# A change to a kernel

A Trainium2 kernel in raw Bass. Each change is traced through the code before it is run; then its result is given, and at the end why.

## The inputs

From the reference program:

~~~python
D_MODEL = 1024
BATCH = 1
SEQ = 256
DEPTH = 1
HEAD_DIM = 64
RMS_EPS = 1e-6
NEG_INF = -1e30
ATTN_SCALE = HEAD_DIM ** -0.5
POOL_WIDTH = 512
POOL_GROUPS = 4
POOL_GROUP_DIM = POOL_WIDTH // POOL_GROUPS
POOL_WINDOWS = (2, 4, 8, 16)
SWA_Q_HEADS = 8
SWA_KV_HEADS = 2
SWA_GROUP = SWA_Q_HEADS // SWA_KV_HEADS
SWA_WINDOW = 128
SWA_BLOCK = 128
SWA_WIDTH = SWA_Q_HEADS * HEAD_DIM
SWA_KV_WIDTH = SWA_KV_HEADS * HEAD_DIM
MOBA_HEADS = 8
MOBA_BLOCK = 256
MOBA_TOPK = 3
MOBA_Q_CHUNK = 64
MOBA_WIDTH = MOBA_HEADS * HEAD_DIM
N_BRANCH = 3
IN_SIZES = (POOL_WIDTH, POOL_WIDTH,
            SWA_WIDTH, SWA_KV_WIDTH, SWA_KV_WIDTH, SWA_WIDTH,
            MOBA_WIDTH, MOBA_WIDTH, MOBA_WIDTH, MOBA_WIDTH,
            N_BRANCH * D_MODEL)
IN_WIDTH = sum(IN_SIZES)
DEPTH_2 = 2
CHUNK = 64
LEFT_CHUNKS = 8
BAND_CHUNKS = LEFT_CHUNKS + 1
BAND = BAND_CHUNKS * CHUNK
MIX_WIDTH = D_MODEL
RWKV_WIDTH = MIX_WIDTH // 2
ATT_WIDTH = MIX_WIDTH - RWKV_WIDTH
DECAY_LORA = 64
def setup_inputs(seed=0):
    out = dict(first_inputs(seed))
    for name, value in second_inputs(seed + 1).items():
        if name != "x":
            out[name + "_2"] = value
    return out
def setup_inputs(seed=0):
    import zlib
    import numpy as np
    out = dict(_drawn_inputs(seed))
    spreads = {}
    factors = {'sink_logits': 8.0,
     'l0_a0_2': 3.565,
     'l0_k_k_2': 4.249,
     'l0_lnx_b_2': 6.618,
     'l1_pw1_b_2': 6.966,
     'l1_dw_b_2': 3.564,
     'l1_ln_b_2': 7.48,
     'l1_pw2_b_2': 4.721}
    for name, (base, spread) in spreads.items():
        noise = np.random.default_rng([zlib.crc32(name.encode()), seed]).standard_normal(out[name].shape)
        drawn = base * np.exp(spread * noise) if base else spread * noise
        out[name] = __import__('jax').numpy.asarray(drawn.astype(out[name].dtype))
    for name, factor in factors.items():
        out[name] = (out[name] * factor).astype(out[name].dtype)
    return out
~~~

## The kernel

This version passes the check below. Parts that the changes do not touch are left out, as marked.

~~~python
from contextlib import ExitStack
import math
import numpy as np
import concourse.bass as bass
from concourse import mybir
F32 = mybir.dt.float32
F32R = mybir.dt.float32r
ALU = mybir.AluOpType
ACT = mybir.ActivationFunctionType
AX_X = mybir.AxisListType.X
P = 128
T = 256
NT = T // P
DM = 1024
KC = DM // P
HD = 64
# ... lines 17 to 25 left out
SHIFTS = 4
TAP_GROUPS = 8
# ... lines 28 to 84 left out
        self.units, self.uses, self.count, self.done = [], {}, [0] * 8, {}
        self.turn = 0
    def use(self, name, bank=None):
        if bank is None:
            bank = self.turn
            self.turn ^= 1
        assert name not in self.uses
        self.uses[name] = (bank, self.count[bank])
        self.count[bank] += 1
        return name
# ... lines 95 to 97 left out
def plan():
# ... lines 99 to 107 left out
        for b, bank in enumerate(banks):
# ... lines 109 to 166 left out
    for pair in range(2):
# ... lines 168 to 201 left out
                    for b in range(4):
                        s.use(f"dn{tag}_{b}", 4 + b)
                s.unit("D", down, 256 * (i - 1), 0, f"dn{tag}_3" if i == FF_STEPS else None)
    ffn("f0", "l0_ffn_up_2", "l0_ffn_down_2")
    norm("n4")
    for i in range(4):
# ... lines 208 to 214 stand in the diff
RW_ORDER = (6, 2, 3, 0, 1, 4, 5)
DOWN = {"f0": "l0_ffn_down_2", "f1": "l1_ffn_down_2"}
UP = {"f0": "l0_ffn_up_2", "f1": "l1_ffn_up_2"}
GAIN = {"n0": "norm_g", "n2": "l0_norm_mix_2", "f0": "l0_norm_ffn_2", "n4": "l1_norm_mix_2",
        "f1": "l1_norm_ffn_2"}
def build(nc, A, consts_d, ext_d, out_d):
# ... lines 221 to 225 left out
    def mat(name):
        a = A[name]
        return a[0] if len(a.shape) == 3 else a
    def vec(name):
        a = A[name]
        return a[0] if len(a.shape) == 2 else a
    ctx = ExitStack()
    with ctx:
        def sb(name, shape, dt=F32):
            return ctx.enter_context(nc.sbuf_tensor(name, shape, dt))
        sems = {}
        def E(name):
            if name not in sems:
                sems[name] = ctx.enter_context(nc.semaphore(name))
            return sems[name]
# ... lines 241 to 247 left out
        xn = sb("xn", [P, NT, DM])
# ... lines 249 to 257 left out
        with ExitStack() as split_ctx:
            xh = split_ctx.enter_context(nc.sbuf_tensor("xh", [P, KC, T], F32R))
            xl = split_ctx.enter_context(nc.sbuf_tensor("xl", [P, KC, T], F32R))
        over = sb("over", [P, 2 * KC * T])
        NSLOT = 13
        arena = sb("arena", [P, NSLOT * 1024])
        banks = ctx.enter_context(nc.psum_tensor("banks", [P, 8, 512], F32))
# ... lines 265 to 270 left out
        def slot(n, count=1):
            return arena[:, n * 1024:(n + count) * 1024]
        def oslot(n, count=1):
            return over[:, n * 1024:(n + count) * 1024]
        def chunks(ap):
            return ap.rearrange("p (c t) -> p c t", t=T)
        def tiles(ap):
            return ap.rearrange("p (s n) -> p s n", s=NT)
        def vcol(name, i=0):
            return vt[:, VROW[name] + i:VROW[name] + i + 1]
        MS = small[:, 0:2]
        SS = small[:, 116:120]
        RSTD, RSQ, MHALF, NMAX = small[:, 2:4], small[:, 4:6], small[:, 6:8], small[:, 8:24]
        DEN, ES = small[:, 24:40], small[:, 40:56]
        HSCALE, EPSG, EPSL = small[:, 72:76], small[:, 76:77], small[:, 77:78]
# ... lines 286 to 288 left out
        hln = small[:, 56:72]
# ... lines 290 to 320 left out
        LD, aT, gT = (ap.rearrange("p c t -> p (c t)") for ap in (ytmp[:, :, :], extra_t[:, :, :], chunks(slot(6))))
        kk, rk, Lc, Pprev = spare(1, 8), spare(0, 8), spare(1, 0), spare(0, 0)
        Pc, Pinv, bonus = slot(9), LD, oslot(3)
        aTil, bTil, kTil, rTil = Pprev, kk, slot(1), slot(0)
        bHat, kHat = rk, Lc
        Bn, Kn, Vn = tiles(slot(3)), tiles(slot(10)), tiles(slot(11))
        Z = oslot(0, 2).rearrange("p (w s h d) -> p w s h d", w=2, s=NT, h=8)
        An = Z[:, 0, :, :, :].rearrange("p s h d -> p s (h d)")
        tset = [[half for pair in places for half in (pair[:, 0:512], pair[:, 512:1024])]
                for places in ((slot(2), kHat, bHat), (slot(9), oslot(2), extra_t.rearrange("p i n -> p (i n)")))]
        WT = chunks(slot(2))
        def products(g):
            return slot((7, 9, 8, 12)[g])
        def S(c):
            place = extra_t if c < 4 else over[:, 2048:3072].rearrange("p (i n) -> p i n", i=2)
            return place[:, (c % 4) // 2, (c % 2) * 256:(c % 2) * 256 + 256]
        SA = tiles(slot(4))
        YT = chunks(LD)
        centred, ysq = chunks(spare(0, 8)), chunks(spare(1, 8))
# ... lines 340 to 347 stand in the diff
            return arena[:, at:at + 8 * UCOLS].rearrange("p (j q t) -> p j q t", j=2, q=4)
        def tap_blocks(i):
            return yover[:, (i % 2) * 2048:(i % 2) * 2048 + 2048].rearrange("p (g b m) -> p g b m", g=TAP_GROUPS, m=32)
        filled = [E(f"filled{b}") for b in range(8)]
        emptied = [E(f"emptied{b}") for b in range(8)]
        def bank(name):
            return banks[:, PL.uses[name][0], :]
        def wait_full(eng, name):
            b, n = PL.uses[name]
            eng.wait_ge(filled[b], n + 1)
        def wait_empty(eng, name):
            b, n = PL.uses[name]
            eng.wait_ge(emptied[b], n + 1)
        def full(name):
            return filled[PL.uses[name][0]]
        def empty(name):
            return emptied[PL.uses[name][0]]
# ... lines 365 to 369 left out
        def head_views(a):
            kind, h = divmod(a, 8)
            hp, pair = HD * (h % 2), h // 2
# ... lines 373 to 383 left out
        def _(sp):
            sp.dma_start(cst[:, 0:P], consts_d[:, 0:P]).then_inc(E("ident_loaded"), 16)
            for s in range(NT):
                sp.dma_start(xn[:, s, :], A["x"][0, s * P:(s + 1) * P, :]).then_inc(E(f"x_loaded{s}"), 16)
            for n in range(NU):
# ... lines 389 to 391 left out
                rows, cols = {"TH": (512, 512), "N": (512, 512), "D": (256, 1024)}.get(kind, (1024, 256))
# ... lines 393 to 397 left out
            for n, (s, a, b) in enumerate(OUT_PIECES):
                sp.wait_ge(E("out_ready"), n + 1)
                sp.dma_start(out_d[0, s * P:(s + 1) * P, a:b], xn[:, s, a:b]).then_inc(E("out_stored"), 16)
            sp.wait_ge(E("out_stored"), 16 * len(OUT_PIECES))
        @block.gpsimd
        def _(pool):
            nc.gpsimd.memset(MHALF, -0.5).then_inc(E("pool_consts"), 1)
            nc.gpsimd.memset(EPSG, 64e-5).then_inc(E("pool_consts"), 1)
            nc.gpsimd.memset(EPSL, 1e-5).then_inc(E("pool_consts"), 1)
# ... lines 407 to 427 left out
            pool.dma_start(poolw, A["pool_w"][0].rearrange("g c d -> c g d")).then_inc(E("poolw_loaded"), 16)
# ... lines 429 to 439 left out
            pool.dma_start(extr[:, 0:257], A["l0_rel_bias_2"]).then_inc(E("rel_loaded"), 16)
            pool.wait_ge(E("rel_loaded"), 16)
            nc.gpsimd.tensor_copy(extr[:, 257:384], extr[:, 256:257].broadcast_to([8, 127])).then_inc(E("rel_extended"), 1)
# ... lines 443 to 459 left out
            pool.dma_start(lora[0:64, 0, :], A["l0_w2_2"]).then_inc(E("lora_loaded"), 16)
            pool.dma_start(lora[64:128, 1, :], A["l0_a2_2"]).then_inc(E("lora_loaded"), 16)
            pool.dma_start(lora[:, 2, :], A["l0_g2_2"]).then_inc(E("lora_loaded"), 16)
            wait_empty(pool, "bo0")
            wait_empty(pool, "bo1")
            for c in range(4):
                nc.gpsimd.tensor_scalar(chunks(bonus)[:, c, :], chunks(bonus)[:, c, :], vcol("l0_lnx_b_2", c), None,
                                        ALU.add).then_inc(E("bonus_shifted"), 1)
# ... lines 468 to 472 left out
            for c in range(4):
                nc.gpsimd.tensor_scalar(chunks(gT)[:, c, :], chunks(gT)[:, c, :], vcol("l0_lnx_w_2", c), None,
                                        ALU.mult).then_inc(E("gates_folded"), 1)
            rows_rstd()
            for c in range(8):
# ... lines 478 to 483 stand in the diff
                for q in range(4):
                    for r in range(SHIFTS):
# ... lines 486 to 494 stand in the diff
        @block.scalar
        def _(act):
            chain = [0]
            unit = [0]
            ysplit = [0]
            def mark(ins):
                chain[0] += 1
                ins.then_inc(E("act_steps"), 1)
            def sync():
                act.wait_ge(E("act_steps"), chain[0])
            def split(u):
# ... lines 506 to 510 left out
                nc.scalar.activation(wh[:, u % WBUFS, :], raw[:, u % RAWS, :], ACT.Copy).then_inc(E("hi_split"), 1)
# ... lines 512 to 514 left out
            def copy_out(dst, name, cols=512, scale=1.0):
# ... lines 516 to 519 left out
                nc.scalar.activation(dst, src, ACT.Copy, scale=scale).then_inc(empty(name), 1)
            def squares(residual=None, gain=False):
# ... lines 522 to 537 left out
            def split_norm(tag):
                for q in range(4):
                    wait_full(act, f"{tag}_t{q}")
                    for i in range(2):
                        k = 2 * q + i
                        nc.scalar.activation(xh[:, k, :], bank(f"{tag}_t{q}")[:, i * T:(i + 1) * T], ACT.Copy,
                                             scale=vcol(GAIN[tag], k)).then_inc(E("norm_hi"), 1)
            def silu_tanh(name, k):
# ... lines 546 to 548 left out
                nc.scalar.activation(thb[:, k % 2, 0:512], bank(name), ACT.Tanh, scale=0.5).then_inc(E("silu_tanh"), 1)
# ... lines 550 to 565 left out
            def heads_step(s, n):
                pair = s // 2
                if s % 2 == 0 and s:
                    for a in (2 * pair - 2, 2 * pair - 1):
# ... lines 570 to 572 left out
                        nc.scalar.activation(ptb[:, a % 2, :], bank(f"pt{a}")[:, 0:384], ACT.Copy).then_inc(empty(f"pt{a}"), 1)
# ... lines 574 to 580 left out
            def heads_moved(s, base, n):
                pair = (base + s) // 2
                if s % 2 == 0 and s:
                    for a in (2 * pair - 2, 2 * pair - 1):
                        wait_full(act, f"pt{a}")
                        wait_full(act, f"o{a // 2 - 1}")
                        nc.scalar.activation(ptb[:, a % 2, :], bank(f"pt{a}")[:, 0:384], ACT.Copy).then_inc(empty(f"pt{a}"), 1)
                elif s > 1:
                    wait_full(act, f"o{pair - 1}")
# ... lines 590 to 607 left out
            nc.scalar.activation(vt[:, 8:NVROWS], bank("vec1")[:, 256 + 8:256 + NVROWS], ACT.Copy)\
                .then_inc(empty("vec1"), 1)
# ... lines 610 to 619 left out
            nc.scalar.activation(omu, vt[:, b:b + 14], ACT.Copy, scale=-1.0, bias=1.0).then_inc(E("vec_cols_ready"), 1)
# ... lines 621 to 689 left out
            for n, u in enumerate(RW_ORDER):
# ... lines 691 to 702 left out
                elif n == 1:
                    for tag, dst, bias in (("z", LD, HW0), ("a", aT, HA0)):
                        for i in range(2):
                            wait_full(act, f"{tag}{i}")
                            for j in range(2):
# ... lines 708 to 710 left out
                                if j:
                                    ins.then_inc(empty(f"{tag}{i}"), 1)
# ... lines 713 to 716 left out
                elif n == 2:
# ... lines 718 to 722 left out
                    nc.scalar.activation(rk, kk, ACT.Square).then_inc(E("kk_squares"), 1)
                elif n == 3:
                    wait_full(act, "kn")
                    nc.scalar.activation(rk[:, 0:T], bank("kn")[:, 0:T], ACT.Sqrt).then_inc(empty("kn"), 1)
                elif n == 5:
                    act.wait_ge(E("prev_log"), 1)
                    nc.scalar.activation(Pc, Lc, ACT.Exp).then_inc(E("decay_exps"), 1)
                    nc.scalar.activation(Pinv, Lc, ACT.Exp, scale=-1.0).then_inc(E("decay_exps"), 1)
# ... lines 731 to 750 left out
            for pair in range(2):
                for i, (name, who) in enumerate(INVERSE):
                    for g in (2 * pair, 2 * pair + 1):
# ... lines 754 to 757 left out
                        if name == "AV":
                            wait_full(act, use)
                            tt, par = divmod(g, 2)
                            nc.scalar.activation(Z[:, 1, tt, par::2, :],
                                                 bank(use)[:, 0:256].rearrange("p (h d) -> p h d", h=4), ACT.Copy)\
                                .then_inc(empty(use), 1)
# ... lines 764 to 775 left out
            def group_squares(t):
                wait_empty(act, f"gm{t}")
                nc.scalar.activation(ysq[:, :, half(t)], centred[:, :, half(t)], ACT.Square).then_inc(E("gn_squares"), 1)
            def group_deviation(t):
                wait_full(act, f"gv{t}")
                nc.scalar.activation(group_sd[:, half(t)], bank(f"gv{t}")[:, 0:P], ACT.Sqrt, scale=1.0 / HD, bias=EPSG)\
                    .then_inc(empty(f"gv{t}"), 1)
# ... lines 783 to 788 left out
            for t in range(NT):
                act.wait_ge(E("rwkv_out"), t + 1)
                nc.scalar.activation(yh[:, 0:4, half(t)], centred[:, :, half(t)], ACT.Copy).then_inc(E("rwkv_hi"), 1)
            for _ in range(2):
                next_unit()
            def ffn(tag, k0, residual):
                split_norm(tag)
                squares(residual)
                for i in range(FF_STEPS + 1):
                    if i < FF_STEPS:
# ... lines 799 to 804 left out
                        nc.scalar.activation(ytmp[:, k % 2, :], bank(name), ACT.Relu).then_inc(empty(name), 1)
# ... lines 806 to 808 left out
                        nc.scalar.activation(yh[:, 2 * (i % 3):2 * (i % 3) + 2, :], chunks(ytmp[:, k % 2, :]),
                                             ACT.Square).then_inc(E("hidden_hi"), 1)
# ... lines 811 to 815 left out
            def taps_out(i):
                wait_full(act, f"taps{i}")
                for j in range(2):
                    c = 2 * i + j
                    nc.scalar.activation(acc[:, c, :], bank(f"taps{i}")[:, j * T:(j + 1) * T], ACT.Identity, scale=0.5,
                                         bias=vcol("l1_dw_b_2", c)).then_inc(empty(f"taps{i}") if j else E("convolved"), 1)
            for i in range(4):
                next_unit()
                if i == 3:
                    taps_out(0)
                if i:
                    act.wait_ge(E("glu"), i)
                for tag, dst, fn, scale, bias in (("pa", ytmp, ACT.Identity, 1.0, lambda c: vcol("l1_pw1_b_2", c)),
                                                  ("pb", thb, ACT.Tanh, 0.5, lambda c: hb[:, c:c + 1])):
                    if tag == "pb":
                        next_unit()
                    wait_full(act, f"{tag}{i}")
                    for j in range(2):
                        ins = nc.scalar.activation(dst[:, 0, j * T:(j + 1) * T], bank(f"{tag}{i}")[:, j * T:(j + 1) * T],
                                                   fn, scale=scale, bias=bias(2 * i + j))
                        if j:
# ... lines 837 to 864 stand in the diff
            squares("dnf1")
        @block.vector
        def _(dve):
            chain = [0]
            unit = [0]
            ysplit = [0]
            def mark(ins):
                chain[0] += 1
                ins.then_inc(E("dve_steps"), 1)
                return chain[0]
            def sync(n=None):
                dve.wait_ge(E("dve_steps"), n or chain[0])
            def split(u):
# ... lines 878 to 882 left out
                nc.vector.tensor_tensor(wl[:, u % WBUFS, :], raw[:, u % RAWS, :], wh[:, u % WBUFS, :].bitcast(F32),
                                        ALU.subtract).then_inc(E("lo_split"), 1)
# ... lines 885 to 918 left out
            def split_norm(tag, qs=range(4)):
                for q in qs:
                    xsplits[0] += 2
                    dve.wait_ge(E("norm_hi"), xsplits[0])
                    for i in range(2):
# ... lines 924 to 927 left out
                        if i:
                            ins.then_inc(empty(f"{tag}_t{q}"), 1)
                        else:
                            mark(ins)
            def silu(name, k):
                dve.wait_ge(E("silu_tanh"), k + 1)
                nc.vector.scalar_tensor_tensor(out=sz[k // 2][:, 2 * (k % 2):2 * (k % 2) + 2, :],
                                               in0=chunks(thb[:, k % 2, 0:512]), scalar=1.0, in1=chunks(bank(name)),
                                               op0=ALU.add, op1=ALU.mult).then_inc(empty(name), 1)
            def split_y(chunk, n):
# ... lines 938 to 940 left out
                nc.vector.tensor_tensor(yl[:, chunk:chunk + n, :], chunks(ytmp[:, k % 2, 0:n * T]),
                                        yh[:, chunk:chunk + n, :].bitcast(F32), ALU.subtract).then_inc(E("y_lo"), 1)
            def scores(a):
# ... lines 944 to 949 left out
                if a < 16:
                    mask = const("mask_swa" if a < 8 else "mask_causal")
                    nc.vector.scalar_tensor_tensor(out=buf, in0=src[:, 0:384], scalar=SCALE, in1=mask, op0=ALU.mult,
                                                   op1=ALU.add).then_inc(empty(f"sc{a}"), 1)
                else:
# ... lines 955 to 957 left out
                    nc.vector.scalar_tensor_tensor(out=buf[:, P:384], in0=src[:, P:384], scalar=SCALE,
                                                   in1=b[:, T - 1::-1], op0=ALU.mult, op1=ALU.add)\
                        .then_inc(empty(f"sc{a}"), 1)
# ... lines 961 to 982 left out
            def heads_out(s, base):
                pair = (base + s) // 2 - 1
                if base == 0:
                    k = ysplit[0]
                    wait_full(dve, f"o{pair}")
                    nc.vector.scalar_tensor_tensor(out=ytmp[:, k % 2, 0:T], in0=bank(f"o{pair}")[:, 0:T], scalar=0.5,
                                                   in1=sz[1 + pair // 4][:, pair % 4, :], op0=ALU.mult, op1=ALU.mult)\
                        .then_inc(empty(f"o{pair}"), 1)
# ... lines 991 to 1229 left out
            for pair in range(2):
                for i, (name, who) in enumerate(INVERSE):
                    for g in (2 * pair, 2 * pair + 1):
# ... lines 1233 to 1254 left out
                        elif name == "ZZ":
                            tt, par = divmod(g, 2)
                            wait_empty(dve, f"Z1_{g}")
                            nc.vector.tensor_tensor(Z[:, :, tt, par::2, :].rearrange("p w h d -> p h w d"),
                                                    bank(use).rearrange("p (h w d) -> p h w d", h=4, w=2),
                                                    ts[0].rearrange("p (h w d) -> p h w d", h=4, w=2), ALU.add)\
                                .then_inc(empty(use), 1)
                    if name == "GD":
                        for g in (2 * pair, 2 * pair + 1):
# ... lines 1264 to 1266 left out
                            nc.vector.tensor_tensor(four(ts[4]), four(ts[0]), idb, ALU.add).then_inc(E("series_begun"), 1)
# ... lines 1268 to 1275 left out
            for c in range(NCH):
# ... lines 1277 to 1284 left out
                for par in range(2):
                    use = f"sa{'eo'[par]}{c}"
                    wait_full(dve, use)
                    nc.vector.tensor_tensor(heads_of(SA[pb:pb + C, tt, :])[:, par::2, :], heads_of(bank(use)[pb:pb + C, 0:T]),
                                            Z[pb:pb + C, 1, tt, par::2, :], ALU.add).then_inc(empty(use), 1)
                upto = const("upinc32").rearrange("p (o t) -> p o t", o=1).broadcast_to([P, 2, P])
                for par in range(2):
# ... lines 1292 to 1294 left out
                    nc.vector.tensor_tensor(products(2 * tt + par)[:, at:at + T].rearrange("p (h t) -> p h t", h=2),
                                            bank(use)[:, 0:T].rearrange("p (h t) -> p h t", h=2), upto, ALU.mult)\
                        .then_inc(empty(use), 1)
                if c < NCH - 1:
                    wait_full(dve, f"st{c}")
                    sync()
                    nc.vector.tensor_tensor(S(c + 1), bank(f"st{c}")[:, 0:T], decayed, ALU.add).then_inc(empty(f"st{c}"), 1)
            def half(ap, t):
                return chunks(ap)[:, :, t * P:(t + 1) * P]
            def centre(t):
                wait_full(dve, f"gm{t}")
                wait_empty(dve, f"y{t}")
                nc.vector.scalar_tensor_tensor(out=centred[:, :, t * P:(t + 1) * P], in0=bank(f"gm{t}").rearrange("p (c t) -> p c t", c=4),
                                               scalar=-1.0 / HD, in1=half(LD, t), op0=ALU.mult, op1=ALU.add)\
                    .then_inc(empty(f"gm{t}"), 1)
# ... lines 1310 to 1313 left out
            def normalize(t):
# ... lines 1315 to 1317 left out
                nc.vector.tensor_tensor(y, y, bank(f"gv_b{t}").rearrange("p (c t) -> p c t", c=4), ALU.mult)\
                    .then_inc(empty(f"gv_b{t}"), 1)
            def gate_and_shift(t):
# ... lines 1321 to 1324 left out
                nc.vector.tensor_tensor(y, y, half(bonus, t), ALU.add).then_inc(E("rwkv_out"), 1)
# ... lines 1326 to 1362 left out
            def ffn_add(tag, s, c):
                name = f"dn{tag}_{2 * s + c}"
                wait_full(dve, name)
                nc.vector.scalar_tensor_tensor(out=xn[:, s, 512 * c:512 * c + 512], in0=bank(name),
                                               scalar=RSQ[:, s:s + 1], in1=xn[:, s, 512 * c:512 * c + 512],
                                               op0=ALU.mult, op1=ALU.add).then_inc(empty(name), 1)
# ... lines 1369 to 1373 left out
            def glu(i):
                wait_empty(dve, f"pa{i}")
                wait_empty(dve, f"pb{i}")
                nc.vector.scalar_tensor_tensor(out=upad[:, 2 * i:2 * i + 2, PAD:PAD + T], in0=chunks(thb[:, 0, 0:512]),
                                               scalar=1.0, in1=chunks(ytmp[:, 0, :]), op0=ALU.add, op1=ALU.mult)\
                    .then_inc(E("glu"), 1)
            def build_taps(i):
                if i >= 2:
                    wait_full(dve, f"taps{i - 2}")
                weights = dwt[:, :].rearrange("p (g b o) -> p g b o", g=TAP_GROUPS, o=1)[:, :, 8 * i:8 * i + 8, :]
                eye = const("eye32").rearrange("p (a b m) -> p a b m", a=1, b=1)
                nc.vector.tensor_tensor(tap_blocks(i), eye.broadcast_to([P, TAP_GROUPS, 8, 32]),
                                        weights.broadcast_to([P, TAP_GROUPS, 8, 32]), ALU.mult)\
                    .then_inc(E("taps_built"), 1)
            for i in range(4):
                next_unit()
# ... lines 1390 to 1431 stand in the diff
            dve.wait_ge(E("gain_loaded"), 32)
            def scale_out(t, a, b):
                nc.vector.scalar_tensor_tensor(out=xn[:, t, a:b], in0=xn[:, t, a:b], scalar=RSTD[:, t:t + 1],
                                               in1=gfin[:, a:b], op0=ALU.mult, op1=ALU.mult).then_inc(E("out_ready"), 1)
            ffn_add("f1", 0, 0), ffn_add("f1", 0, 1)
            mean_squares(0).then_inc(E("mean_square"), 1)
            ffn_add("f1", 1, 0), ffn_add("f1", 1, 1)
            rstd_of(0)
            scale_out(0, 0, DM)
            mean_squares(1).then_inc(E("mean_square"), 1)
            rstd_of(1)
            scale_out(1, 0, DM // 2)
            scale_out(1, DM // 2, DM)
        @block.tensor
        def _(pe):
            mm = nc.tensor.matmul
            seen = [0] * 8
            unit = [0]
            def take(name):
                b, n = PL.uses[name]
                assert n == seen[b], name
                seen[b] += 1
                if n:
                    pe.wait_ge(emptied[b], n)
                return bank(name)
            def give(ins, name):
                ins.then_inc(full(name), 1)
            def wait_chunk(source, k):
# ... lines 1460 to 1466 stand in the diff
                mm(out, hh, mh, start=start, stop=False)
                mm(out, hh, ml, start=False, stop=False)
                return mm(out, hl, mh, start=False, stop=stop)
            def arrived(u):
                assert u == unit[0], (u, unit)
                unit[0] += 1
                pe.wait_ge(E("hi_split"), u + 1)
                pe.wait_ge(E("lo_split"), u + 1)
            def w_views(u, cols):
                return (wh[:, u % WBUFS, :].rearrange("p (j n) -> p j n", n=cols),
                        wl[:, u % WBUFS, :].rearrange("p (j n) -> p j n", n=cols))
            def t_unit(name, source=None, halves=False):
# ... lines 1479 to 1481 left out
                out = take(name)
# ... lines 1483 to 1573 left out
            def heads_step(s, base, n):
                first = (base + s) // 2 * 2
# ... lines 1576 to 1709 left out
            for n, u in enumerate(RW_ORDER):
                t_unit(f"rw{u}", None if n else "n2")
                if n == 1:
                    pe.wait_ge(E("lora_loaded"), 48)
                    pe.wait_ge(E("xw_tanh"), 1)
                    for i in range(2):
                        outs = [take(f"z{i}"), take(f"a{i}")]
                        for j in range(2):
                            c = 2 * i + j
                            last = [mm(out[:, j * T:(j + 1) * T], lora[rows, m, c * P:(c + 1) * P], xwa[rows, :],
# ... lines 1720 to 1832 left out
            def both_parities(one, n=4):
                for p in range(n):
                    last = [one(p, par) for par in range(2)]
# ... lines 1836 to 1933 left out
            def ffn(tag, k0):
                for i in range(FF_STEPS + 1):
# ... lines 1936 to 1944 left out
                    for s in range(NT):
                        for c in range(2):
# ... lines 1947 to 1950 left out
                            for k in range(2):
                                cs, rs = slice(512 * c, 512 * c + 512), slice(s * P, (s + 1) * P)
                                ins = three(banks[:, b, :], yh[:, buf + k, rs], yl[:, buf + k, rs], h[:, k, cs], l[:, k, cs],
                                            j == 0 and k == 0, j == FF_STEPS - 1 and k == 1)
                            if j == FF_STEPS - 1:
                                give(ins, f"dn{tag}_{2 * s + c}")
                    if j < FF_STEPS - 1:
                        ins.then_inc(E("unit_summed"), 1)
            ffn("f0", 0)
            norm_transposes("n4")
# ... lines 1961 to 1998 stand in the diff
def kernel(**inputs):
    import concourse.bacc as bacc
    from concourse.bass_utils import run_bass_kernel_spmd
    nc = bacc.Bacc("TRN2", target_bir_lowering=False, num_devices=1)
    arrays, A = {}, {}
    for name, value in inputs.items():
        a = np.ascontiguousarray(value)
        arrays[f"in_{name}"] = a
        A[name] = nc.dram_tensor(f"in_{name}", a.shape, mybir.dt.from_np(a.dtype), kind="ExternalInput").ap()
# ... lines 2008 to 2011 left out
    build(nc, A, consts_d, ext_d, out_d)
    return run_bass_kernel_spmd(nc, [arrays], core_ids=[0]).results[0]["out"]
~~~

## The check

Each version is built for the chip and then run in the instruction-level simulator with its race detector on. The run must end, and the outputs must be finite and agree with the reference within bounds. A version can fail by a data race, a semaphore race, a deadlock, NaN or inf, wrong values, a read of memory that it has not written, or a refusal by the build. The simulator fills memory that was never written with NaN and refuses most reads of bytes that still belong to an earlier tile.

## Change 1, to the kernel above

~~~diff
--- before.py
+++ after.py
@@ -208,7 +208,8 @@
         s.unit("T", "l1_pw1_2", 0, 256 * i, s.use(f"pa{i}"))
         s.unit("T", "l1_pw1_2", 0, DM + 256 * i, s.use(f"pb{i}"))
         s.use(f"taps{i}", 4 + i)
-    s.use("lnm"), s.use("lnv")
+    s.use("taps3b", 4)
+    s.use("lnc"), s.use("lnm"), s.use("lnv")
     proj_out("pw", "l1_pw2_2")
     ffn("f1", "l1_ffn_up_2", "l1_ffn_down_2")
     return s
@@ -340,8 +341,11 @@
         group_sd = thb[:, 1, 0:T]
         acc = chunks(slot(0, 2))
         upad = arena[:, 2048:2048 + 8 * UCOLS].rearrange("p (c t) -> p c t", t=UCOLS)
-        lnsq = chunks(slot(5, 2))
-        lnsd = slot(7)[:, T:2 * T]
+        lnsq = chunks(slot(8, 2))
+        ln_sums, ln_sq_sums = arena[:, 7424:7936], arena[:, 7936:7936 + T]
+        ln_shift = arena[:, 10240:10240 + T]
+        ln_late = chunks(arena[:, 10496:10496 + 4 * T])
+        lnsd, ln_mean_sq, ln_rest = (arena[:, 11520 + i * T:11520 + (i + 1) * T] for i in range(3))
         pw2b = yover[:, 4096:5120]
         def shifted(i):
             at = 5120 + (i % 3) * 8 * UCOLS
@@ -478,6 +482,9 @@
                 nc.gpsimd.memset(upad[:, c, 0:PAD], 0.0).then_inc(E("pad_zeroed"), 1)
                 nc.gpsimd.memset(upad[:, c, PAD + T:UCOLS], 0.0).then_inc(E("pad_zeroed"), 1)
             for i in range(4):
+                if i == 1:
+                    pool.dma_start(pw2b, bass.AP(tensor=A["l1_pw2_b_2"].tensor, offset=0, ap=[[0, P], [1, DM]]))\
+                        .then_inc(E("pw2b_loaded"), 16)
                 pool.wait_ge(E("glu"), i + 1)
                 if i >= 3:
                     wait_full(pool, f"taps{i - 3}")
@@ -486,9 +493,18 @@
                         pool.dma_start(shifted(i)[32 * r:32 * r + 32, :, q, 0:UCOLS - SHIFTS],
                                        upad[32 * q:32 * q + 32, 2 * i:2 * i + 2, r:r + UCOLS - SHIFTS])\
                             .then_inc(E(f"rows_shifted{i % 3}"), 16)
-            pool.dma_start(pw2b, bass.AP(tensor=A["l1_pw2_b_2"].tensor, offset=0, ap=[[0, P], [1, DM]]))\
-                .then_inc(E("pw2b_loaded"), 16)
-            pool.wait_ge(E("ln_lo"), 4)
+            wait_empty(pool, "lnm")
+            rest2 = ln_rest.rearrange("p (o t) -> p o t", o=1).broadcast_to([P, 2, T])
+            for k in range(2, 4):
+                if k == 2:
+                    wait_empty(pool, "taps2")
+                else:
+                    wait_empty(pool, "taps3"), wait_empty(pool, "taps3b")
+                pool.wait_ge(E("ln_squares"), 3 if k == 2 else 5)
+                wait_full(pool, "lnm")
+                nc.gpsimd.tensor_tensor(acc[:, 2 * k:2 * k + 2, :], acc[:, 2 * k:2 * k + 2, :], rest2, ALU.subtract)\
+                    .then_inc(E("ln_late_centred"), 1)
+            pool.wait_ge(E("ln_lo"), 5)
             pool.dma_start(gfin, bass.AP(tensor=A["final_norm_2"].tensor, offset=0, ap=[[0, P], [1, DM]]))\
                 .then_inc(E("gain_loaded"), 16)
             rows_rstd()
@@ -837,28 +853,48 @@
                             ins.then_inc(empty(f"{tag}{i}"), 1)
                         else:
                             mark(ins)
-            for i in range(1, 4):
-                taps_out(i)
-            for k in range(4):
-                if k == 3:
-                    wait_empty(act, "lnm")
-                else:
-                    act.wait_ge(E("ln_centred"), k + 1)
-                nc.scalar.activation(lnsq[:, 2 * k:2 * k + 2, :], acc[:, 2 * k:2 * k + 2, :], ACT.Square)\
+            taps_out(1)
+            wait_full(act, "lnc")
+            nc.scalar.activation(ln_shift, bank("lnc")[:, 0:T], ACT.Copy, scale=2.0 / DM).then_inc(empty("lnc"), 1)
+            mark(nc.scalar.activation(NMAX[:, 0:1], EPSL, ACT.Sqrt))
+            def ln_square(first, n):
+                nc.scalar.activation(lnsq[:, first:first + n, :], acc[:, first:first + n, :], ACT.Square)\
                     .then_inc(E("ln_squares"), 1)
-            wait_full(act, "lnv")
-            nc.scalar.activation(lnsd, bank("lnv")[:, 0:T], ACT.Sqrt, scale=1.0 / DM, bias=EPSL).then_inc(empty("lnv"), 1)
-            def ln_tanh(k):
-                act.wait_ge(E("ln_divided"), k + 1)
-                for c in (2 * k, 2 * k + 1):
-                    nc.scalar.activation(lnsq[:, c, :], acc[:, c, :], ACT.Tanh, scale=hln[:, c:c + 1],
-                                         bias=hln[:, 8 + c:9 + c]).then_inc(E("ln_tanh"), 1)
-            def ln_hi(k):
-                act.wait_ge(E("ln_silu"), k + 1)
-                nc.scalar.activation(xh[:, 2 * k:2 * k + 2, :], lnsq[:, 2 * k:2 * k + 2, :], ACT.Copy, scale=0.5)\
+            for k in range(2):
+                act.wait_ge(E("ln_centred"), k + 1)
+                ln_square(2 * k, 2)
+            wait_empty(act, "taps2")
+            ln_square(4, 2)
+            wait_empty(act, "taps3")
+            ln_square(6, 1)
+            wait_empty(act, "taps3b")
+            ln_square(7, 1)
+            wait_full(act, "lnm")
+            nc.scalar.activation(ln_rest, bank("lnm")[:, 0:T], ACT.Copy, scale=1.0 / DM).then_inc(empty("lnm"), 1)
+            wait_empty(act, "lnm")
+            nc.scalar.activation(ln_mean_sq, ln_rest, ACT.Square).then_inc(E("ln_mean_sq"), 1)
+            wait_empty(act, "lnv")
+            nc.scalar.activation(lnsd, lnsd, ACT.Sqrt, bias=EPSL).then_inc(E("ln_deviation"), 1)
+            def ln_tanh(c):
+                act.wait_ge(E("ln_divided"), c // 2 + 1)
+                nc.scalar.activation(lnsq[:, c, :], acc[:, c, :], ACT.Tanh, scale=hln[:, c:c + 1],
+                                     bias=hln[:, 8 + c:9 + c]).then_inc(E("ln_tanh"), 1)
+            def ln_affine(c):
+                act.wait_ge(E("ln_tanh"), c + 1)
+                nc.scalar.activation(acc[:, c, :], acc[:, c, :], ACT.Identity, scale=vcol("l1_ln_w_2", c),
+                                     bias=vcol("l1_ln_b_2", c)).then_inc(E("ln_affine"), 1)
+            def ln_hi(n, first, count):
+                act.wait_ge(E("ln_silu"), n + 1)
+                nc.scalar.activation(xh[:, first:first + count, :], lnsq[:, first:first + count, :], ACT.Copy, scale=0.5)\
                     .then_inc(E("ln_hi"), 1)
-            ln_tanh(0), ln_tanh(1), ln_hi(0), ln_hi(1)
-            ln_tanh(2), ln_tanh(3), ln_hi(2), ln_hi(3)
+            ln_tanh(0), ln_tanh(1)
+            ln_hi(0, 0, 1), ln_hi(1, 1, 1)
+            ln_tanh(2), ln_tanh(3), ln_affine(2), ln_affine(3)
+            ln_hi(2, 2, 2)
+            ln_tanh(4), ln_tanh(5), ln_affine(4), ln_affine(5)
+            ln_hi(3, 4, 2)
+            ln_tanh(6), ln_tanh(7), ln_affine(6), ln_affine(7)
+            ln_hi(4, 6, 2)
             for _ in range(4):
                 next_unit()
             ffn("f1", FF_STEPS, "pw")
@@ -1390,42 +1426,94 @@
                 next_unit()
                 glu(i)
                 build_taps(i)
-            wait_full(dve, "lnm")
             def on_pairs(col):
                 return col.rearrange("p (o t) -> p o t", o=1).broadcast_to([P, 2, T])
-            for k in range(4):
-                ins = nc.vector.scalar_tensor_tensor(out=acc[:, 2 * k:2 * k + 2, :], in0=on_pairs(bank("lnm")[:, 0:T]),
-                                                     scalar=-1.0 / DM, in1=acc[:, 2 * k:2 * k + 2, :], op0=ALU.mult,
-                                                     op1=ALU.add)
-                ins.then_inc(empty("lnm") if k == 3 else E("ln_centred"), 1)
-            wait_empty(dve, "lnv")
-            dve.wait_ge(E("ln_centred"), 3)
+            def pair(k):
+                return acc[:, 2 * k:2 * k + 2, :]
+            def two_halves(ap):
+                mark(nc.vector.tensor_tensor(ap[:, 0:T], ap[:, 0:T], ap[:, T:2 * T], ALU.add))
+            dve.wait_ge(E("pw2b_loaded"), 16)
+            for s in range(NT):
+                mark(nc.vector.tensor_tensor(xn[:, s, :], xn[:, s, :], pw2b, ALU.add))
+            wait_empty(dve, "taps0"), wait_empty(dve, "taps1")
+            wait_full(dve, "taps1")
+            mark(nc.vector.tensor_tensor(chunks(ln_sums), pair(0), pair(1), ALU.add))
+            sync()
+            nc.vector.tensor_tensor(ln_sums[:, 0:T], ln_sums[:, 0:T], ln_sums[:, T:2 * T], ALU.add).then_inc(E("ln_early_sum"), 1)
+            wait_empty(dve, "lnc")
+            for k in range(2):
+                nc.vector.tensor_tensor(pair(k), pair(k), on_pairs(ln_shift), ALU.subtract).then_inc(E("ln_centred"), 1)
+            wait_full(dve, "taps2")
+            for c in range(4):
+                ins = nc.vector.tensor_scalar(ln_late[:, c, :], ln_shift, vcol("l1_dw_b_2", 4 + c), None, ALU.subtract)
+                mark(ins)
+            sync()
+            def late_out(use, first, n):
+                wait_full(dve, use)
+                nc.vector.scalar_tensor_tensor(out=acc[:, first:first + n, :], in0=chunks(bank(use)[:, 0:n * T]), scalar=0.5,
+                                               in1=ln_late[:, first - 4:first - 4 + n, :], op0=ALU.mult, op1=ALU.subtract)\
+                    .then_inc(empty(use), 1)
+            late_out("taps2", 4, 2)
+            wait_empty(dve, "taps2")
+            nc.vector.tensor_tensor(ln_sums[:, T:2 * T], acc[:, 4, :], acc[:, 5, :], ALU.add).then_inc(E("ln_late_sum"), 1)
+            sq_sums = lnsq[:, 0:2, :]
+            for k in (1, 2):
+                dve.wait_ge(E("ln_squares"), k + 1)
+                if k == 2:
+                    sync()
+                mark(nc.vector.tensor_tensor(sq_sums, sq_sums, lnsq[:, 2 * k:2 * k + 2, :], ALU.add))
+            sync()
+            nc.vector.tensor_tensor(ln_sq_sums, lnsq[:, 0, :], lnsq[:, 1, :], ALU.add).then_inc(E("ln_square_sum"), 1)
+            late_out("taps3", 6, 1)
+            late_out("taps3b", 7, 1)
+            def centre(k):
+                nc.vector.tensor_tensor(pair(k), pair(k), on_pairs(ln_rest), ALU.subtract).then_inc(E("ln_centred"), 1)
             wait_empty(dve, "lnm")
+            dve.wait_ge(E("ln_squares"), 2)
+            centre(0)
+            wait_full(dve, "lnv")
+            dve.wait_ge(E("ln_mean_sq"), 1)
+            nc.vector.scalar_tensor_tensor(out=lnsd, in0=bank("lnv")[:, 0:T], scalar=1.0 / DM, in1=ln_mean_sq, op0=ALU.mult,
+                                           op1=ALU.subtract).then_inc(empty("lnv"), 1)
+            centre(1)
+            dve.wait_ge(E("ln_deviation"), 1)
             mark(nc.vector.reciprocal(lnsd, lnsd))
             sync()
             def ln_divide(k):
-                nc.vector.tensor_tensor(acc[:, 2 * k:2 * k + 2, :], acc[:, 2 * k:2 * k + 2, :], on_pairs(lnsd), ALU.mult)\
-                    .then_inc(E("ln_divided"), 1)
-            def ln_silu(k):
-                dve.wait_ge(E("ln_tanh"), 2 * k + 2)
-                for c in (2 * k, 2 * k + 1):
-                    mark(nc.vector.tensor_scalar(acc[:, c, :], acc[:, c, :], vcol("l1_ln_w_2", c), vcol("l1_ln_b_2", c),
-                                                 ALU.mult, ALU.add))
-                sync()
-                nc.vector.scalar_tensor_tensor(out=lnsq[:, 2 * k:2 * k + 2, :], in0=lnsq[:, 2 * k:2 * k + 2, :], scalar=1.0,
-                                               in1=acc[:, 2 * k:2 * k + 2, :], op0=ALU.add, op1=ALU.mult)\
+                if k < 2:
+                    dve.wait_ge(E("ln_centred"), k + 3)
+                else:
+                    dve.wait_ge(E("ln_late_centred"), k - 1)
+                nc.vector.tensor_tensor(pair(k), pair(k), on_pairs(lnsd), ALU.mult).then_inc(E("ln_divided"), 1)
+            def ln_affine(c):
+                dve.wait_ge(E("ln_tanh"), c + 1)
+                mark(nc.vector.tensor_scalar(acc[:, c, :], acc[:, c, :], vcol("l1_ln_w_2", c), vcol("l1_ln_b_2", c),
+                                             ALU.mult, ALU.add))
+            def ln_silu(first, n):
+                nc.vector.scalar_tensor_tensor(out=lnsq[:, first:first + n, :], in0=lnsq[:, first:first + n, :], scalar=1.0,
+                                               in1=acc[:, first:first + n, :], op0=ALU.add, op1=ALU.mult)\
                     .then_inc(E("ln_silu"), 1)
-            def ln_lo(k):
-                dve.wait_ge(E("ln_hi"), k + 1)
-                nc.vector.scalar_tensor_tensor(out=xl[:, 2 * k:2 * k + 2, :], in0=lnsq[:, 2 * k:2 * k + 2, :], scalar=0.5,
-                                               in1=xh[:, 2 * k:2 * k + 2, :].bitcast(F32), op0=ALU.mult,
+            def ln_lo(n, first, count):
+                dve.wait_ge(E("ln_hi"), n + 1)
+                nc.vector.scalar_tensor_tensor(out=xl[:, first:first + count, :], in0=lnsq[:, first:first + count, :], scalar=0.5,
+                                               in1=xh[:, first:first + count, :].bitcast(F32), op0=ALU.mult,
                                                op1=ALU.subtract).then_inc(E("ln_lo"), 1)
-            ln_divide(0), ln_divide(1), ln_silu(0), ln_silu(1), ln_lo(0), ln_lo(1)
-            ln_divide(2), ln_divide(3), ln_silu(2), ln_silu(3), ln_lo(2), ln_lo(3)
-            dve.wait_ge(E("pw2b_loaded"), 16)
-            for s in range(NT):
-                mark(nc.vector.tensor_tensor(xn[:, s, :], xn[:, s, :], pw2b, ALU.add))
-            sync()
+            def ln_pair(k):
+                dve.wait_ge(E("ln_affine"), 2 * k)
+                ln_silu(2 * k, 2)
+            ln_divide(0)
+            ln_affine(0), sync(), ln_silu(0, 1)
+            ln_affine(1), sync(), ln_silu(1, 1)
+            ln_divide(1)
+            ln_lo(0, 0, 1), ln_lo(1, 1, 1)
+            ln_divide(2)
+            ln_pair(1)
+            ln_lo(2, 2, 2)
+            ln_divide(3)
+            ln_pair(2)
+            ln_lo(3, 4, 2)
+            ln_pair(3)
+            ln_lo(4, 6, 2)
             add_residual("pw", norm="f1")
             split_norm("f1", (2, 3))
             ffn("f1", FF_STEPS)
@@ -1460,7 +1548,7 @@
                 if source == "merged":
                     pe.wait_ge(E("merged_lo"), k + 1)
                 elif source == "ln":
-                    pe.wait_ge(E("ln_lo"), k // 2 + 1)
+                    pe.wait_ge(E("ln_lo"), (1, 2, 3, 3, 4, 4, 5, 5)[k])
                 elif source:
                     wait_empty(pe, f"{source}_t{k // 2}")
             def three(out, hh, hl, mh, ml, start, stop):
@@ -1961,38 +2049,47 @@
             def conv_taps(i):
                 pe.wait_ge(E("taps_built"), i + 1)
                 pe.wait_ge(E(f"rows_shifted{i % 3}"), 256 * (i // 3 + 1))
-                out = take(f"taps{i}")
                 for j in range(2):
-                    for g in range(TAP_GROUPS):
-                        for q in range(4):
-                            ins = mm(out[32 * q:32 * q + 32, j * T:(j + 1) * T], tap_blocks(i)[:, g, 4 * j + q, :],
-                                     shifted(i)[:, j, q, SHIFTS * g:SHIFTS * g + T], start=g == 0, stop=g == TAP_GROUPS - 1)
-                give(ins, f"taps{i}")
+                    conv_half(i, j, f"taps{i}", not j, j)
+            def conv_half(i, j, use, first, last):
+                out = take(use) if first else bank(use)
+                cols = slice(0, T) if first else slice(T, 2 * T)
+                for g in range(TAP_GROUPS):
+                    for q in range(4):
+                        ins = mm(out[32 * q:32 * q + 32, cols], tap_blocks(i)[:, g, 4 * j + q, :],
+                                 shifted(i)[:, j, q, SHIFTS * g:SHIFTS * g + T], start=g == 0, stop=g == TAP_GROUPS - 1)
+                if last:
+                    give(ins, use)
             for i in range(4):
                 t_unit(f"pa{i}", None if i else "n4")
                 t_unit(f"pb{i}")
                 if i == 2:
                     conv_taps(0)
             conv_taps(1)
-            conv_taps(2)
             ones = const("ones")
-            out = take("lnm")
-            def channel_sums(first, end):
-                for c in range(first, end):
-                    if c % 2:
-                        wait_empty(pe, f"taps{c // 2}")
-                    else:
-                        pe.wait_ge(E("convolved"), c // 2 + 1)
-                    ins = mm(out[:, 0:T], ones, acc[:, c, :], start=c == 0, stop=c == 7)
-                return ins
-            channel_sums(0, 6)
-            conv_taps(3)
-            give(channel_sums(6, 8), "lnm")
-            out = take("lnv")
-            for c in range(8):
-                pe.wait_ge(E("ln_squares"), c // 2 + 1)
-                ins = mm(out[:, 0:T], ones, lnsq[:, c, :], start=c == 0, stop=c == 7)
-            give(ins, "lnv")
+            pe.wait_ge(E("taps_built"), 3)
+            pe.wait_ge(E("rows_shifted2"), 256)
+            conv_half(2, 0, "taps2", True, False)
+            pe.wait_ge(E("ln_early_sum"), 1)
+            give(mm(take("lnc")[:, 0:T], ones, ln_sums[:, 0:T], start=True, stop=True), "lnc")
+            conv_half(2, 1, "taps2", False, True)
+            pe.wait_ge(E("taps_built"), 4)
+            pe.wait_ge(E("rows_shifted0"), 512)
+            conv_half(3, 0, "taps3", True, True)
+            sums, squares = take("lnm")[:, 0:T], take("lnv")[:, 0:T]
+            pe.wait_ge(E("ln_late_sum"), 1)
+            mm(sums, ones, ln_sums[:, T:2 * T], start=True, stop=False)
+            pe.wait_ge(E("ln_square_sum"), 1)
+            mm(squares, ones, ln_sq_sums, start=True, stop=False)
+            conv_half(3, 1, "taps3b", True, True)
+            wait_empty(pe, "taps3")
+            mm(sums, ones, acc[:, 6, :], start=False, stop=False)
+            pe.wait_ge(E("ln_squares"), 4)
+            mm(squares, ones, lnsq[:, 6, :], start=False, stop=False)
+            wait_empty(pe, "taps3b")
+            give(mm(sums, ones, acc[:, 7, :], start=False, stop=True), "lnm")
+            pe.wait_ge(E("ln_squares"), 5)
+            give(mm(squares, ones, lnsq[:, 7, :], start=False, stop=True), "lnv")
             proj_out("pw", xh, xl, "ln", norm="f1")
             ffn("f1", FF_STEPS)
 _OUT = ((1, T, DM), "float32")
~~~

### Trace

1. Hunks in order.
- Plan: adds use `taps3b` on bank 4, and `lnc` before `lnm`, `lnv` on the alternating banks 0/1.
- Buffers: `lnsq` moves to slots 8-9. New are `ln_sums` 7424:7936, `ln_sq_sums` 7936:8192, `ln_shift` 10240:10496, `ln_late` 10496:11520, and `ln_mean_sq`, `ln_rest`, which share 11520:12288 with the moved `lnsd`.
- Pool: the `pw2b` DMA moves to `i == 1`; Pool subtracts `ln_rest` from `acc` 4..7 (`ln_late_centred`); the `ln_lo` wait becomes 5.
- ACT: keeps `taps_out` 0 and 1 only; adds `ln_shift`, a Sqrt into `NMAX[:, 0:1]`, five squares, `ln_rest`, `ln_mean_sq`, `ln_affine`.
- DVE: the `pw2b` add moves early; early and late sums, `late_out`, variance, five `ln_silu`/`ln_lo` steps.
- PE `wait_chunk`: new `ln_lo` table.
- PE tail: `conv_half`, `lnc`, interleaved `lnm`/`lnv` groups.

2. Banks. `pa`/`pb` alternate and leave the turn at b. So `lnc` gets b, `lnm` 1-b and `lnv` b. PE take order on b is `pa3`, `lnc`, `lnv`; on 1-b it is `pb3`, `lnm`; on bank 4 it is `taps0`, `taps3b`. This matches `use` order. Three uses flip the turn for later uses, which address banks by name. The open groups `sums` and `squares` sit in different banks, and `taps3b` opens on bank 4, so no `start=True` clears an open group.

3. Do the new buffers overlap `shifted`? `UCOLS` is defined in left-out lines. `upad` at 2048 must end by 5120, so UCOLS ≤ 384. The taps read up to `4*7+256 = 284` of `UCOLS - SHIFTS` columns, so UCOLS ≥ 288. With 288 and 2304 per buffer:
- `shifted(0)` is 5120:7424, and `ln_sums` begins exactly at 7424.
- `shifted(1)` is 7424:9728.
- `shifted(2)` is 9728:12032.
- `shifted(3)` reuses 5120:7424.

`ln_sums` and `ln_sq_sums` lie in `shifted(1)`. `ln_shift`, `ln_late`, `lnsd` and `ln_mean_sq` lie in `shifted(2)`. `lnsq` (8192:10240) spans both, and `ln_rest` (12032:12288) lies in neither.

4. `ln_sums`. The first write follows `wait_full(dve, "taps1")`, so PE has finished `shifted(1)`. The reads of `acc` 0..3 follow `wait_empty` on `taps0` and `taps1`. Only the j=1 activation increments `empty`; j=0 increments `convolved`. The Trainium skill's page "PSUM — Partial Sum Buffer" calls the ScalarE queue strict FIFO, which gives issue order. Whether completion of j=1 covers j=0 it does not say. This stays a possible race on `acc[:, 0]` and `acc[:, 2]`.

5. Does the write of `ln_shift` overlap reads of `shifted(2)`? `shifted` has view `p (j q t)` with t = 288.
- j=0 covers 9728:10880: q0 9728:10016, q1 10016:10304, q2 10304:10592, q3 10592:10880.
- j=1 covers 10880:12032.

`ln_shift` 10240:10496 lies wholly in j=0. ACT writes it after `wait_full(act, "lnc")`. The `lnc` matmul is issued after `conv_half(2, 0, ...)`. The page "TensorE: Matmul & The Clock Gate" states matmuls start and end in program order, so j=0 has been read. The concurrent `conv_half(2, 1)` reads only 10880 onward. The bytes are disjoint and the suspicion closes.

6. `ln_late` 10496:11520 reaches into j=1, and DVE writes it after `wait_full(dve, "taps2")`. `lnsq` chunks are 256 wide.
- `ln_square(0, 2)` writes 8192:8704 and `ln_square(2, 2)` writes 8704:9216, both in `shifted(1)`, which is finished.
- `ln_square(4, 2)` writes 9216:9728.
- Chunks 6 and 7 cover 9728:10240, written after `wait_empty` on `taps3` and `taps3b`.

`lnsd` and `ln_mean_sq` are written after `lnv` and `lnm` fill, all after `taps2` is full.

7. `pw2b = yover[:, 4096:5120]` is now loaded at `i == 1`, after Pool saw `glu` ≥ 1. `tap_blocks` uses 0:4096 and is disjoint. The definition of `yover` and its earlier users are left out. The early `xn += pw2b` follows DVE's `glu(3)`, which follows `pa3`, and so the `n4` transposes (lines left out). It is `mark`ed, and later `sync()` calls cover it before `add_residual`.

8. Values.
- `ln_shift` is the sum of 512 channels × 2/1024, their mean, so centred chunks 0..3 sum to zero.
- `ln_late = shift - b`, and `late_out` gives `0.5·taps - (shift - b)`, the shifted value.
- `lnm` sums chunks 4+5, 6 and 7, so `ln_rest` is the mean of the shifted values over 1024.
- `lnv` sums squares of chunks 0..5 (pair 0 += pair 1 += pair 2, halves added), then 6 and 7.
- The variance is `lnv/DM - rest²`, and all four pairs subtract `rest` before the divide.

The arithmetic agrees with layer norm.

9. Read-before-overwrite.
- `ln_sums[:, T:2T]` is rewritten after a `sync()` whose marks follow the early add, and `lnc` depended on `ln_early_sum`.
- DVE rewrites `lnsq[0:2]` after `ln_squares` ≥ 2. For k=2 it uses ≥ 3 plus `sync()`.
- `centre(0)` and `centre(1)` follow `ln_squares` ≥ 2 and `wait_empty lnm`.
- Pool k=2 needs `ln_squares` ≥ 3 and full `lnm`, which chains through `ln_late_sum`. Pool k=3 needs ≥ 5 and full `lnm`, covering PE's reads of `acc` 6 and 7.
- Tanh overwrites `lnsq[c]` after `ln_divided`, which follows `ln_deviation`, empty `lnv` and full `lnv`, so all square readers are done.
- `ln_divide` waits for `ln_centred` ≥ 3 and 4, and `ln_late_centred` ≥ 1 and 2. Each semaphore has one producing engine.

10. Deadlock?
- PE `lnc` needs `ln_early_sum`. DVE reaches it after `build_taps(3)` (full `taps1`), `pw2b_loaded` and ACT's `taps_out(1)`.
- `rows_shifted0` ≥ 512 comes from Pool i=3 before its `wait_empty lnm`.
- `ln_late_sum` and `ln_square_sum` need only `taps2` and three squares.
- `take("taps3b")` needs `taps0` emptied by ACT.
- In the tail, ACT `ln_hi(0)` and `ln_hi(1)` need silu 1 and 2, which need tanh 1 and 2.
- `ln_tanh(2)` needs divide 2, issued before `ln_lo(0)`.
- `ln_pair(1)` needs affine ≥ 2 (chunks 2, 3). `ln_hi(2)` needs silu 3, and tanh 4 needs divide 3, issued earlier.
- `ln_pair(2)` needs affine ≥ 4, then `ln_hi(3)`. Tanh 6 needs divide 4, issued before `ln_pair(2)`. `ln_pair(3)` needs 6.

No cycle appears. `ln_lo` totals 5, and the table 1,2,3,3,4,4,5,5 matches chunks 0, 1, 2-3, 4-5, 6-7.

11. Removed waits and operands. PE's `convolved` waits go; the semaphore still increments twice with no waiter. Pool touches SBUF only. DVE instructions take one PSUM input each. PE writes bank 6 columns T:2T before `full`, and DVE reads only after it. The Sqrt reads `EPSL`, set by Pool's memset at the start, and writes `NMAX[:, 0:1]`, whose users are left out.

12. Weighing. No certain fault was found. The riskiest new access is ACT's `ln_shift` write inside `shifted(2)` while PE still reads it. `wait_full(act, "lnc")` and the j=0/j=1 split at 10880 close it. Left possible are the uncovered j=0 writes of step 4 and the earlier `pw2b` load of step 7, both races. The forecast is a pass.

Verdict before the run: it passes the check (chance of passing: 66 in 100).

### Result

The version passed the check.

## Why change 1 passed

A near version failed with a data race:

~~~text
PsumBankConflict: PSUM bank conflict (core 0): DVE READ(banks) and the earlier Activation READ(banks) both use PSUM bank 0, partitions 0-31, and nothing orders them: the earlier instruction is Activation instruction #447 and engine DVE is only synchronized with Activation instructions through #444.
Prior Instruction I-1491 : ACT Activation out=[dt.float32@arena_set+12032:[[13312, 128], [1, 256]]] in=[dt.float32@banks_set:[[4096, 128], [1, 256]], 0, 0.0009765625, 0] func=ActivationFunctionType.Copy  update:S[ln_rest]++1
[cut]
~~~

From that version to this one (the hunks that bear on the fault; 2 others are left out):

~~~diff
--- before.py
+++ after.py
@@ -871,6 +871,7 @@
             ln_square(7, 1)
             wait_full(act, "lnm")
-            nc.scalar.activation(ln_mean_sq, bank("lnm")[:, 0:T], ACT.Square, scale=1.0 / DM).then_inc(E("ln_mean_sq"), 1)
-            nc.scalar.activation(ln_rest, bank("lnm")[:, 0:T], ACT.Copy, scale=1.0 / DM).then_inc(E("ln_rest"), 1)
+            nc.scalar.activation(ln_rest, bank("lnm")[:, 0:T], ACT.Copy, scale=1.0 / DM).then_inc(empty("lnm"), 1)
+            wait_empty(act, "lnm")
+            nc.scalar.activation(ln_mean_sq, ln_rest, ACT.Square).then_inc(E("ln_mean_sq"), 1)
             wait_empty(act, "lnv")
             nc.scalar.activation(lnsd, lnsd, ACT.Sqrt, bias=EPSL).then_inc(E("ln_deviation"), 1)
@@ -1467,7 +1468,6 @@
             late_out("taps3b", 7, 1)
             def centre(k):
-                nc.vector.scalar_tensor_tensor(out=pair(k), in0=on_pairs(bank("lnm")[:, 0:T]), scalar=-1.0 / DM, in1=pair(k),
-                                               op0=ALU.mult, op1=ALU.add).then_inc(E("ln_centred"), 1)
-            wait_full(dve, "lnm")
+                nc.vector.tensor_tensor(pair(k), pair(k), on_pairs(ln_rest), ALU.subtract).then_inc(E("ln_centred"), 1)
+            wait_empty(dve, "lnm")
             dve.wait_ge(E("ln_squares"), 2)
             centre(0)
~~~

The tightest place is the `lnm` bank, whose mean is needed by ACT, DVE and Pool. Here ACT is its only reader: `ln_rest` is copied out with `.then_inc(empty("lnm"), 1)`, `ln_mean_sq` is squared from the SBUF copy after `wait_empty(act, "lnm")`, and DVE's `centre(k)` subtracts `on_pairs(ln_rest)` after `wait_empty(dve, "lnm")`.

In the near version ACT read the bank twice, for `ln_mean_sq` and then for `ln_rest`, while DVE's `centre(0)` also read `bank("lnm")` after only `wait_full(dve, "lnm")` and `ln_squares` ≥ 2. The message names ACT's `ln_rest` copy (I-1491, scale 0.0009765625 = 1/1024) against a DVE read of bank 0. That read fits `centre(0)`: the message has DVE ordered after ACT only through #444, so after neither of ACT's two bank reads, #446 and #447. `wait_full` orders each reader after PE, not the readers against each other.

The rule comes from the message and agrees with the Trainium skill's page "PSUM — Partial Sum Buffer": two engines on one bank × quadrant at the same time collide, read against read included, and colliding readers mostly get wrong data.

The other PSUM results that this change adds or gives a new reader also have one reader each: ACT for `lnc`, DVE for `lnv`, `taps2`, `taps3` and `taps3b`. A chip run is not run.

The trace in hindsight. Steps 9 and 10 carried the forecast; step 9 quotes `wait_empty lnm` before `centre(0)`, the line that holds. The trace never asked whether two engines read one PSUM bank, and step 12 named `ln_shift` as the riskiest access instead. Steps 3, 5 and 6 rested on an inferred UCOLS of 288; step 7 and the `NMAX` check in step 11 rested on left-out lines. The run raised no race on step 4's j=0 writes or on step 7's early `pw2b` load. That settles both for the simulator only.

To carry over. When a change gives a matmul result to more than one engine, list the readers of each PSUM bank. A wait on the fill orders each reader after PE, not the readers of one fill against each other, so a ScalarE read and a VectorE read of one bank × quadrant need an order between them, or a single reader that copies to SBUF.
